# HGRN layer, sparse attention layer, two convolutional FFNs and final norm

A Trainium2 kernel in Tile, and a series of changes to it. Each change is traced through the code, then its result is given.

The kernel keeps the residual stream in `hT` and runs an HGRN recurrence, an FFN, a top-128 sparse attention layer and a second FFN over 512 tokens. Each projection operand is split into a high and a low F32R part, and `mm3` sums three products in PSUM banks drawn from one tag of eight. Python generators interleave the work: `weave` advances a main generator and spends its cost on the generators in `side`, so side work is placed between the steps of the projections, while TensorE is scheduled by hand. Weights stream through three-slot tags, the gain-scaled input lives in four slots of tag "x" that the attention's `px` tiles later share, and the relative bias passes through the DRAM tile `Z`. Tracked tile accesses become semaphores that order the engines and DMAs, and a tile's slot passes on once its last accessor is done.

## The inputs

The reference program's inputs, by name, type and shape:

~~~text
x: float32 [1, 512, 1024]
attn_norm: float32 [2, 1024]
ffn_norm: float32 [2, 1024]
hgrn_w_in: float32 [1, 1024, 4096]
hgrn_w_out: float32 [1, 1024, 1024]
hgrn_gate_norm: float32 [1, 128]
hgrn_lower_bounds: float32 [1, 1024]
dsa_w_in: float32 [1, 1024, 1864]
dsa_w_out: float32 [1, 1024, 1024]
rel_bias: float32 [32, 16]
ffn_w_up: float32 [2, 1024, 5632]
ffn_conv_w: float32 [2, 3, 5632]
ffn_conv_b: float32 [2, 5632]
ffn_w_down: float32 [2, 2816, 1024]
final_norm: float32 [1024]
~~~

## The kernel

This version passes the check below.

~~~python
from contextlib import ExitStack
import concourse.bass as bass
import concourse.tile as tile
from concourse import mybir
from concourse._compat import with_exitstack
from concourse.masks import make_identity
F32 = mybir.dt.float32
F32R = mybir.dt.float32r
BF16 = mybir.dt.bfloat16
U8 = mybir.dt.uint8
AF = mybir.ActivationFunctionType
ALU = mybir.AluOpType
PSUM = bass.MemoryType.PSUM
DRAM = bass.MemoryType.DRAM
P = 128
D = 1024
T = 512
KB = D // P
TT = T // P
EPS = 1e-6
NEG = -1e30
TINY = 1e-30
DFF = 2816
FB = DFF // P
NH = 8
AH = 16
BAND = 384
LEVELS = (4, 8, 16)
REL_BUCKETS = 32
REL_MAX = 128
START, RATE, LEV = 3.8, 0.55, 1.25
class Halves:
    def __getitem__(self, at):
        p, k, c = at
        n = KB // 2
        if isinstance(k, slice):
            return self.tiles[k.start // n][p, k.start % n:k.start % n + k.stop - k.start, c]
        return self.tiles[k // n][p, k % n, c]
@with_exitstack
def trunk(ctx: ExitStack, tc: tile.TileContext, xT, vecs, convs, hgrn_w_in, hgrn_w_out, dsa_w_in, dsa_w_out,
          rel_bias, ffn_w_up, ffn_w_down, c_masks, c_onehot, out, dbg=None, stop=99):
    nc = tc.nc
    dbg = dbg or {}
    ctx.enter_context(tc.manual_schedule(engines={mybir.EngineType.PE}))
    const = ctx.enter_context(tc.tile_pool(name="const", bufs=1))
    wraw = ctx.enter_context(tc.tile_pool(name="wraw", bufs=3))
    wsp = ctx.enter_context(tc.tile_pool(name="wsp", bufs=3))
    ps = ctx.enter_context(tc.tile_pool(name="ps", bufs=8, space=PSUM))
    dram = ctx.enter_context(tc.tile_pool(name="dram", bufs=1, space=DRAM))
    def bank(name):
        return ps.tile([P, 512], F32, name=name, tag="bank")
    def show(key, ap):
        if key in dbg:
            nc.sync.dma_start(dbg[key], ap)
    xp = ctx.enter_context(tc.tile_pool(name="xp", bufs=1))
    hT = xp.tile([P, KB, T], F32, name="hT")
    xs = ctx.enter_context(tc.tile_pool(name="xs", bufs=4))
    xh, xl = Halves(), Halves()
    def new_x():
        for x in (xh, xl):
            x.tiles = [xs.tile([P, KB // 2, T], F32R, name="x", tag="x") for _ in range(2)]
    new_x()
    nrm = ctx.enter_context(tc.tile_pool(name="nrm", bufs=2))
    cols = const.tile([P, 49], F32, name="cols")
    nc.scalar.dma_start(cols, vecs)
    gn_col = cols[:, 48:49]
    ident = const.tile([P, P], F32, name="ident")
    make_identity(nc, ident)
    convc = const.tile([P, 2, 4, 2 * FB], F32, name="convc")
    ones = const.tile([P, 2], F32, name="ones")
    nc.vector.memset(ones, 1.0)
    warm = const.tile([P, 2], F32, name="warm")
    nc.scalar.activation(warm, ones, AF.Exp)
    half = const.tile([P, 4], F32, name="half")
    nc.gpsimd.memset(half, -0.5)
    ones_r = const.tile([P, P], F32R, name="ones_r")
    nc.vector.memset(ones_r.bitcast(F32), 1.0)
    wb = bank("wb")
    for _ in range(8):
        nc.tensor.matmul(wb, ones_r, ones_r[:, None, :].to_broadcast([P, 4, P]), start=True, stop=True)
    rstd_c = const.tile([P, TT], F32, name="rstd_c")
    rstd_r = const.tile([P, T], F32, name="rstd_r")
    far = const.tile([P, AH], F32, name="far")
    sqa = const.tile([P, T], F32, name="sqa")
    Z = dram.tile([AH, BAND], F32, name="Z")
    def gain(base, k):
        return cols[:, base + k:base + k + 1]
    def late_constants():
        yield 6.0
        raw = wraw.tile([P, 1024], F32, name="wr", tag="wr")
        mk = raw[:, :len(LEVELS) * P + 192]
        nc.scalar.dma_start(mk, c_masks)
        nc.vector.tensor_copy(masks, mk[:, 192:].rearrange("p (l t) -> p l t", t=P))
        for i in range(3):
            nc.vector.tensor_copy(pairs[:, i], mk[:, None, i * 64:i * 64 + 64].to_broadcast([P, TT, 64]))
        nc.scalar.dma_start(convc.rearrange("p l w b -> p (l w b)"), convs)
        nc.scalar.dma_start(far, bass.AP(tensor=rel_bias.tensor, offset=rel_bias.offset + (REL_BUCKETS - 1) * AH,
                                         ap=[[0, P], [1, AH]]))
        rb, oneh = raw[:REL_BUCKETS, 1000:1000 + AH], raw[:REL_BUCKETS, 576:576 + BAND]
        nc.scalar.dma_start(rb, rel_bias)
        nc.scalar.dma_start(oneh, c_onehot)
        yield 6.0
        pz = bank("pz")
        nc.tensor.matmul(pz[:AH, :BAND], rb, oneh, start=True, stop=True)
        bz = mk[:AH, :BAND]
        nc.vector.memset(bz, -NEG)
        nc.scalar.activation(bz[:, 127:383], pz[:AH, :256][:, ::-1], AF.Copy, scale=-1.0)
        nc.scalar.dma_start(Z, bz)
    def split_gain(base, k):
        nc.scalar.activation(xh[:, k, :], hT[:, k, :], AF.Copy, scale=gain(base, k))
        nc.vector.scalar_tensor_tensor(xl[:, k, :], hT[:, k, :], gain(base, k), xh[:, k, :].bitcast(F32),
                                       op0=ALU.mult, op1=ALU.subtract)
    lo_engine = [nc.vector]
    def split(dst_h, dst_l, src, lo=nc.vector, hi=None):
        if hi:
            hi.tensor_copy(dst_h, src)
        else:
            nc.scalar.activation(dst_h, src, AF.Copy)
        lo.tensor_tensor(dst_l, src, dst_h.bitcast(F32), op=ALU.subtract)
    def wunit(src, nk, n, first=False, dst=None):
        raw = wraw.tile([P, 1024], F32, name="wr", tag="wr")
        rv = raw[:, :nk * n].rearrange("p (k n) -> p k n", k=nk)
        nc.sync.dma_start(rv, src.rearrange("(k p) n -> p k n", p=P))
        if dst:
            hi, lo = (a.rearrange("p a b -> p (a b)") for a in dst)
        else:
            hi = wsp.tile([P, 1024], F32R, name="whi", tag="whi")
            lo = wsp.tile([P, 1024], F32R, name="wlo", tag="wlo")
        split(hi[:, :nk * n], lo[:, :nk * n], raw[:, :nk * n], lo_engine[0], nc.vector if first else None)
        return (hi[:, :nk * n].rearrange("p (k n) -> p k n", k=nk),
                lo[:, :nk * n].rearrange("p (k n) -> p k n", k=nk))
    def mm3(o, ah, al, bh, bl, start, stop):
        nc.tensor.matmul(o, ah, bh, start=start, stop=False)
        nc.tensor.matmul(o, ah, bl, start=False, stop=False)
        nc.tensor.matmul(o, al, bh, start=False, stop=stop)
    def proj_T(w, c0, n=P, hook=None):
        wh, wl = wunit(w[:, c0:c0 + n], KB, n)
        o = bank("pj")
        for k in range(KB):
            mm3(o[:n], wh[:, k, :], wl[:, k, :], xh[:, k, :], xl[:, k, :], k == 0, k == KB - 1)
            yield 0.65
            if hook and k in hook:
                hook[k]()
        return o
    side, done = [], set()
    def add_side(gen, rate=1.0):
        side.append([gen, rate, 0.0])
    def step(e):
        c = next(e[0], None)
        if c is None:
            side.remove(e)
        else:
            e[2] -= c
    def weave(gen):
        for c in gen:
            for e in list(side):
                e[2] += c * e[1]
                while e in side and e[2] > 0:
                    step(e)
    def drain(until=lambda: False):
        while side and not until():
            step(side[0])
            side.append(side.pop(0)) if side else None
    def square(n, pool=None):
        if n == 0:
            nc.scalar.activation(sqa, hT[:, n, :], AF.Square)
        else:
            sq = pool.tile([P, T], F32, name="sq", tag="tmp", bufs=3) if pool else nrm.tile([P, T], F32, name="sq", bufs=1)
            nc.scalar.activation(sq, hT[:, n, :], AF.Square)
            (nc.gpsimd if pool else nc.vector).tensor_tensor(sqa, sqa, sq, op=ALU.add)
    def after_block(base, n):
        if base is not None:
            split_gain(base, n)
        square(n)
        if base is None:
            add_side(turn_out(n))
    def turn_out(n):
        nc.scalar.activation(hT[:, n, :], hT[:, n, :], AF.Copy, scale=gain(40, n))
        yield 4.0 + 1.2 * (n % 4)
        pt = bank("pt")
        for t in range(TT):
            nc.tensor.transpose(pt[:, t * P:(t + 1) * P], hT[:, n, t * P:(t + 1) * P], ident)
        nc.scalar.activation(hT[:, n, :], pt, AF.Copy)
        yield 0.5
    def norm_chain(wait=3.6):
        norms.append(0)
        yield wait
        pq = bank("pq")
        nc.tensor.matmul(pq, ones_r.bitcast(F32), sqa, start=True, stop=True)
        dg = nrm.tile([P, T], F32, name="sq", bufs=1).rearrange("p (a b) -> p a b", b=P)
        ms = nrm.tile([P, TT], F32, name="ms")
        nc.vector.tensor_tensor(dg, pq.rearrange("p (a b) -> p a b", b=P),
                                ident[:, None, :].to_broadcast([P, TT, P]), op=ALU.mult)
        nc.vector.reduce_sum(ms, dg, axis=mybir.AxisListType.X)
        nc.vector.tensor_scalar(ms, ms, 1.0 / D, EPS, op0=ALU.mult, op1=ALU.add)
        nc.gpsimd.tensor_tensor(rstd_c, ms, half, op=ALU.pow)
        yield 4.2
        pr = bank("pr")
        for t in range(TT):
            nc.tensor.transpose(pr[:, t * P:(t + 1) * P], rstd_c[:, t:t + 1].to_broadcast([P, P]), ident)
        nc.scalar.activation(rstd_r, pr, AF.Copy)
        done.add(f"rows{len(norms)}")
    norms = []
    def rows():
        assert f"rows{len(norms)}" in done
        return rstd_r
    def out_proj(w, nk, bh, bl, base, need=None, pre=(), groups=((0, 4), (4, 2), (6, 1), (7, 1))):
        pre = list(pre)
        for n0, nn in groups:
            acc = [bank("px") for _ in range(nn)]
            step_k = 8 // nn
            for k0 in range(0, nk, step_k):
                kn = min(step_k, nk - k0)
                wh, wl = pre.pop(0) if pre else wunit(w[k0 * P:(k0 + kn) * P, n0 * P:(n0 + nn) * P], kn, nn * P)
                for kk in range(kn):
                    k = k0 + kk
                    if need:
                        need(k)
                    for n in range(nn):
                        mm3(acc[n], wh[:, kk, n * P:(n + 1) * P], wl[:, kk, n * P:(n + 1) * P],
                            bh[:, k, :], bl[:, k, :], k == 0, k == nk - 1)
                        yield 0.65
            for n in range(nn):
                nc.vector.tensor_tensor(hT[:, n0 + n, :], acc[n], hT[:, n0 + n, :], op=ALU.add)
                after_block(base, n0 + n)
    def last_blocks(w, nk, bh, bl):
        parts = []
        for hf in range(2):
            cs = slice(hf * 256, hf * 256 + 256)
            acc = [bank("px")[:, :256] for _ in range(2)]
            for n in range(2):
                for k0 in range(0, nk, 4):
                    kn = min(4, nk - k0)
                    if hf == n == 0:
                        i = len(parts)
                        at_ = (xh[:, 2 * i:2 * i + 2, :], xl[:, 2 * i:2 * i + 2, :]) if i < 4 else None
                        parts.append(wunit(w[k0 * P:(k0 + kn) * P, 6 * P:], kn, 2 * P, dst=at_))
                    wh, wl = parts[k0 // 4]
                    for kk in range(kn):
                        k = k0 + kk
                        mm3(acc[n], wh[:, kk, n * P:(n + 1) * P], wl[:, kk, n * P:(n + 1) * P],
                            bh[:, k, cs], bl[:, k, cs], k == 0, k == nk - 1)
                        yield 0.33
                add_side(leave(hf, n, acc[n], cs))
    leaving = {}
    def leave(hf, n, acc, cs):
        h, s2 = hT[:, 6 + n, cs], nrm.tile([P, T], F32, name="sq", bufs=1)[:, :256]
        nc.vector.tensor_tensor(h, acc, h, op=ALU.add)
        nc.scalar.activation(s2, h, AF.Square)
        nc.vector.tensor_scalar(h, h, gain(40, 6 + n), None, op0=ALU.mult)
        if n == 0:
            nc.vector.tensor_tensor(sqa[:, cs], sqa[:, cs], s2, op=ALU.add)
            leaving[hf] = bank("pt").rearrange("p (n t d) -> p t n d", t=2, n=2)
            pq = [bank("pq") for _ in range(2)]
            leaving["pq", hf] = pq
        pt, pq = leaving[hf], leaving["pq", hf]
        yield 2.0
        for t in range(2):
            ts_ = slice(t * P, (t + 1) * P)
            nc.tensor.matmul(pq[t][:, :1], s2[:, ts_] if n else sqa[:, cs][:, ts_], ones[:, 0:1],
                             start=n == 0, stop=n == 1)
        for t in range(2):
            nc.tensor.transpose(pt[:, t, n], h[:, t * P:(t + 1) * P], ident)
        if n == 0:
            return
        ms = nrm.tile([P, TT], F32, name="ms")
        for t in range(2):
            nc.vector.tensor_scalar(ms[:, t:t + 1], pq[t][:, :1], 1.0 / D, EPS, op0=ALU.mult, op1=ALU.add)
        nc.gpsimd.tensor_tensor(rstd_c[:, :2], ms[:, :2], half[:, :2], op=ALU.pow)
        hv = hT.rearrange("p n (t d) -> p t n d", t=TT)
        yield 0.5
        for t in range(2):
            sc_, tt = rstd_c[:, t:t + 1], 2 * hf + t
            nc.vector.tensor_scalar(hv[:, tt, :6], hv[:, tt, :6], sc_, None, op0=ALU.mult)
            nc.scalar.activation(hv[:, tt, 6:], pt[:, t], AF.Copy, scale=sc_)
            nc.sync.dma_start(out[0, tt * P:(tt + 1) * P, :].rearrange("p (n d) -> p n d", d=P), hv[:, tt])
    def ffn(l, next_base):
        with tc.tile_pool(name=f"ff{l}", bufs=1) as fp, tc.tile_pool(name=f"fw{l}", bufs=2) as fw:
            ah = fp.tile([P, FB, T], F32R, name="ah")
            al = fp.tile([P, FB, T], F32R, name="al")
            ub = [fp.tile([P, T + 2], F32, name=f"ub{i}") for i in range(4)]
            for u in ub:
                nc.gpsimd.memset(u[:, 0:2], 0.0)
            def conv(o, b, i):
                u = ub[i]
                nc.vector.tensor_tensor(u[:, 2:], o, rows(), op=ALU.mult)
                c = fw.tile([P, T], F32, name="c", bufs=4)
                cc = [convc[:, l, w, b:b + 1] for w in range(4)]
                nc.scalar.activation(c, u[:, 2:], AF.Identity, scale=cc[2], bias=cc[3])
                nc.vector.scalar_tensor_tensor(c, u[:, 1:T + 1], cc[1], c, op0=ALU.mult, op1=ALU.add)
                nc.vector.scalar_tensor_tensor(c, u[:, 0:T], cc[0], c, op0=ALU.mult, op1=ALU.add)
                return c
            def finish(j, pg, pu):
                g = conv(pg, j, (2 * j) % 4)
                nc.scalar.activation(g, g, AF.Silu)
                u = conv(pu, FB + j, (2 * j + 1) % 4)
                nc.vector.tensor_tensor(g, g, u, op=ALU.mult)
                split(ah[:, j, :], al[:, j, :], g)
            def up():
                pend = None
                for j in range(FB):
                    pg = yield from proj_T(ffn_w_up[l], j * P)
                    if pend:
                        finish(*pend)
                    pu = yield from proj_T(ffn_w_up[l], DFF + j * P)
                    pend = (j, pg, pu)
                yield 0
                finish(*pend)
            add_side(norm_chain())
            weave(up())
            assert not side
            if next_base is None:
                weave(out_proj(ffn_w_down[l], FB, ah, al, None, groups=((0, 4), (4, 2))))
                weave(last_blocks(ffn_w_down[l], FB, ah, al))
            else:
                weave(out_proj(ffn_w_down[l], FB, ah, al, next_base))
    w_in = hgrn_w_in[0]
    sh = ctx.enter_context(ExitStack())
    hg = sh.enter_context(tc.tile_pool(name="hg", bufs=1))
    hw = sh.enter_context(tc.tile_pool(name="hw", bufs=2))
    masks = hg.tile([P, len(LEVELS), P], U8, name="masks")
    pairs = hg.tile([P, 3, TT, 64], U8, name="pairs")
    vN = hg.tile([P, TT, D], F32, name="vN")
    oh = hg.tile([P, NH, T], F32R, name="oh")
    ol = hg.tile([P, NH, T], F32R, name="ol")
    lb_e = hg.tile([P, NH], F32, name="lb_e")
    lb = hg.tile([P, NH], F32, name="lb")
    omlb = hg.tile([P, NH], F32, name="omlb")
    lbr = hg.tile([P, NH], F32, name="lbr")
    bl = cols[:, 32:40]
    def lower_bound():
        nc.vector.tensor_tensor(lb_e, bl, bl, op=ALU.subtract)
        nc.scalar.activation(lb_e, lb_e, AF.Exp)
        nc.vector.reciprocal(lbr, lb_e)
        nc.vector.tensor_tensor(lb_e, lb_e, lbr, op=ALU.mult)
        nc.vector.tensor_tensor(lb, lb_e, lb_e, op=ALU.subtract)
        nc.vector.tensor_scalar(omlb, lb, -1.0, 1.0, op0=ALU.mult, op1=ALU.add)
    def values(half_):
        acc = [bank("pn") for _ in range(TT)]
        hs = slice(half_ * 512, half_ * 512 + 512)
        k0 = 0
        for nk in ((1, 1, 1, 1, 2, 2) if half_ == 0 else (2, 2, 2, 2)):
            if half_ == 0:
                nc.sync.dma_start(hT[:, k0:k0 + nk, :], xT[:, k0:k0 + nk, :])
            c0 = 2 * D + half_ * 512
            wh, wl = wunit(w_in[k0 * P:(k0 + nk) * P, c0:c0 + 512], nk, 512, half_ == 0 and k0 == 0)
            for kk in range(nk):
                k = k0 + kk
                if half_ == 0:
                    split_gain(0, k)
                    square(k, pool=hw)
                ts_ = [slice(t * P, (t + 1) * P) for t in range(TT)]
                if half_ == 0 and k == 0:
                    for i, (x_, w_) in enumerate(((xh, wh), (xh, wl), (xl, wh))):
                        for t in range(TT):
                            nc.tensor.matmul(acc[t], x_[:, k, ts_[t]], w_[:, kk, :], start=i == 0, stop=False)
                    yield 2.6
                    continue
                for t in range(TT):
                    mm3(acc[t], xh[:, k, ts_[t]], xl[:, k, ts_[t]], wh[:, kk, :], wl[:, kk, :],
                        k == 0, k == KB - 1)
                    yield 0.65
            k0 += nk
        if half_ == 0:
            add_side(norm_chain(2.5))
            add_side(late_constants())
        for t in range(TT):
            if half_ == 0:
                continue
            nc.scalar.activation(vN[:, t, hs], acc[t], AF.Copy, scale=rstd_c[:, t:t + 1])
        if half_ == 0:
            vacc.extend(acc)
    vacc = []
    def values_out():
        for t in range(TT):
            nc.scalar.activation(vN[:, t, :512], vacc[t], AF.Copy, scale=rstd_c[:, t:t + 1])
    heads = {}
    def fq(h):
        hs = slice(h, h + 1)
        pf = yield from proj_T(w_in, D + h * P)
        f = hw.tile([P, T], F32, name="f", bufs=3)
        k = hw.tile([P, T], F32, name="k", bufs=3)
        def forget():
            fr = hw.tile([P, T], F32, name="fr", tag="tmp", bufs=3)
            nc.vector.tensor_tensor(fr, pf, rows(), op=ALU.mult)
            nc.scalar.activation(f, fr, AF.Sigmoid)
            nc.scalar.activation(k, fr, AF.Sigmoid, scale=-1.0)
            nc.vector.tensor_scalar(f, f, omlb[:, hs], lb[:, hs], op0=ALU.mult, op1=ALU.add)
            nc.vector.tensor_scalar(f, f, TINY, None, op0=ALU.max)
            nc.vector.tensor_scalar(k, k, omlb[:, hs], None, op0=ALU.mult)
            if h == 0:
                values_out()
        pq = yield from proj_T(w_in, h * P, hook={3: forget})
        q = hw.tile([P, T], F32, name="q", bufs=3)
        nc.vector.tensor_tensor(q, pq, rows(), op=ALU.mult)
        heads[h] = [q, f, k]
    def gate(h):
        pg = yield from proj_T(w_in, 3 * D + h * P)
        g = hw.tile([P, T], F32, name="g")
        nc.vector.tensor_tensor(g, pg, rows(), op=ALU.mult)
        gs = hw.tile([P, T], F32, name="gs", tag="tmp", bufs=3)
        nc.scalar.activation(gs, g, AF.Sigmoid)
        nc.gpsimd.tensor_tensor(g, g, gs, op=ALU.mult)
        heads[h].append(g)
    def recur(h):
        q, f, k = heads[h]
        Sd = hw.tile([P, TT, P], F32, name="Sd")
        S1 = hw.tile([P, 2, P], F32, name="S1")
        S2 = hw.tile([P, 2, 256], F32, name="S2")
        qf = hw.tile([P, T], F32, name="qf")
        nc.vector.tensor_tensor(qf, q, f, op=ALU.mult)
        w = [hw.tile([P, T], F32, name=f"w{i}", tag="tmp", bufs=3) for i in range(3)]
        q2, k2, f2 = (a.rearrange("p (n two) -> p n two", two=2) for a in (qf, k, f))
        q4, k4 = (a.rearrange("p (n four) -> p n four", four=4) for a in (qf, k))
        ftree = hw.tile([P, T], F32, name="ftree")
        nc.gpsimd.tensor_tensor(w[1][:, :256], k2[:, :, 0], q2[:, :, 1], op=ALU.mult)
        nc.vector.tensor_tensor(ftree[:, :256], f2[:, :, 0], f2[:, :, 1], op=ALU.mult)
        nc.vector.tensor_tensor(w[0], q, k, op=ALU.mult)
        nc.vector.tensor_tensor(q2[:, :, 1], q2[:, :, 1], f2[:, :, 0], op=ALU.mult)
        nc.vector.tensor_tensor(k2[:, :, 0], k2[:, :, 0], f2[:, :, 1], op=ALU.mult)
        for i, o in ((0, w[1][:, 256:]), (1, w[2][:, :256])):
            nc.gpsimd.tensor_tensor(o.rearrange("p (n two) -> p n two", two=2), q4[:, :, 2:],
                                    k4[:, :, i:i + 1].to_broadcast([P, P, 2]), op=ALU.mult)
        trees = [ftree[:, :256], 256]
        def decay(m):
            if 2 * m >= T:
                return
            ft, off = trees
            nb = T // (2 * m)
            fv = ft.rearrange("p (n two) -> p n two", two=2)
            qv = qf.rearrange("p (n two m) -> p n two m", two=2, m=m)
            kv = k.rearrange("p (n two m) -> p n two m", two=2, m=m)
            nc.vector.tensor_tensor(qv[:, :, 1, :], qv[:, :, 1, :],
                                    fv[:, :, 0:1].to_broadcast([P, nb, m]), op=ALU.mult)
            nc.vector.tensor_tensor(kv[:, :, 0, :], kv[:, :, 0, :],
                                    fv[:, :, 1:2].to_broadcast([P, nb, m]), op=ALU.mult)
            if 4 * m < T:
                nft = ftree[:, off:off + nb]
                nc.vector.tensor_tensor(nft, fv[:, :, 0], fv[:, :, 1], op=ALU.mult)
                trees[:] = [nft, off + nb]
        wp = []
        for i, n in enumerate((512, 512, 256)):
            wh = hw.tile([P, n], F32R, name=f"wh{i}", bufs=1)
            wl = hw.tile([P, n], F32R, name=f"wl{i}", bufs=1)
            split(wh, wl, w[i][:, :n], nc.gpsimd)
            wp.append((wh, wl))
        yield START if h else 6.0
        decay(2)
        pd = [bank("pd")[:, :n] for n in (512, 512, 256)]
        for i in range(3):
            nc.tensor.matmul(pd[i], ones_r, wp[i][0], start=True, stop=False)
            nc.tensor.matmul(pd[i], ones_r, wp[i][1], start=False, stop=True)
        yield 1.1
        nc.vector.tensor_tensor(Sd, pd[0].rearrange("p (a b) -> p a b", b=P),
                                ident[:, None, :].to_broadcast([P, TT, P]), op=ALU.mult)
        Sf = Sd.rearrange("p a b -> p (a b)")
        pm = [pairs[:, i].rearrange("p a b -> p (a b)") for i in range(3)]
        nc.vector.copy_predicated(Sf.rearrange("p (n two) -> p n two", two=2)[:, :, 1], pm[0], pd[1][:, :256])
        for i, o in ((1, pd[1][:, 256:]), (2, pd[2])):
            nc.vector.copy_predicated(Sf.rearrange("p (n four) -> p n four", four=4)[:, :, 2:],
                                      pm[i].rearrange("p (n two) -> p n two", two=2),
                                      o.rearrange("p (n two) -> p n two", two=2))
        m = 4
        while m < T:
            pl = bank("pl")
            plv = pl.rearrange("p (a b) -> p a b", b=P)
            if m < 32:
                for t in range(TT):
                    ts_ = slice(t * P, (t + 1) * P)
                    nc.tensor.matmul(pl[:, ts_], k[:, ts_], qf[:, ts_], start=True, stop=True)
            elif m < 128:
                qc = qf.rearrange("p (i n two m) -> p i n two m", i=2, two=2, m=m)
                for i in range(2):
                    nc.tensor.matmul(pl[:, i * P:(i + 1) * P], kc[:, i * P:(i + 1) * P], qc[:, i, :, 1, :],
                                     start=True, stop=True)
            elif m == 128:
                for i in range(2):
                    nc.tensor.matmul(pl[:, i * P:(i + 1) * P], k[:, 2 * i * P:(2 * i + 1) * P],
                                     qf[:, (2 * i + 1) * P:(2 * i + 2) * P], start=True, stop=True)
            else:
                for i in range(2):
                    nc.tensor.matmul(pl[:, i * 256:(i + 1) * 256], k[:, i * P:(i + 1) * P],
                                     qf[:, 256:], start=True, stop=True)
            yield LEV
            decay(m)
            if m in (16, 32):
                kc = hw.tile([P, 256], F32, name="kc")
                nc.scalar.activation(kc.rearrange("p (n m) -> p n m", m=2 * m),
                                     k.rearrange("p (n two m) -> p n two m", two=2, m=2 * m)[:, :, 0, :], AF.Copy)
            if m in LEVELS:
                nc.vector.copy_predicated(
                    Sd, masks[:, LEVELS.index(m), None, :].to_broadcast([P, TT, P]), plv)
            elif m < 128:
                n = P // (2 * m)
                for r in range(P // m):
                    tl, s0 = r // n, r % n * 2 * m
                    nc.scalar.activation(Sd[s0:s0 + m, tl::2, s0 + m:s0 + 2 * m],
                                         plv[r * m:(r + 1) * m, :2, r * m:(r + 1) * m], AF.Copy)
            elif m == 128:
                nc.scalar.activation(S1, plv[:, :2], AF.Copy)
            else:
                nc.scalar.activation(S2, pl.rearrange("p (a b) -> p a b", b=256), AF.Copy)
            m *= 2
        yield 0
        po = bank("po")
        hs = slice(h * P, (h + 1) * P)
        for t in range(TT):
            for s in range(t + 1):
                if s == t:
                    st = Sd[:, t, :]
                elif s // 2 == t // 2:
                    st = S1[:, s // 2, :]
                else:
                    st = S2[:, s, (t - 2) * P:(t - 1) * P]
                nc.tensor.matmul(po[:, t * P:(t + 1) * P], st, vN[:, s, hs], start=s == 0, stop=s == t)
            yield 0.22 * (t + 1)
        sq = hw.tile([P, P], F32, name="sqo")
        so = hw.tile([P, TT], F32, name="so")
        for t in range(TT):
            nc.scalar.activation(sq, po[:, t * P:(t + 1) * P], AF.Square, accum_out=so[:, t:t + 1])
        nc.gpsimd.tensor_scalar(so, so, 1.0 / P, EPS, op0=ALU.mult, op1=ALU.add)
        ro = hw.tile([P, TT], F32, name="ro")
        nc.gpsimd.tensor_tensor(ro, so, half, op=ALU.pow)
        y = hw.tile([P, TT, P], F32, name="y")
        for t in range(TT):
            nc.scalar.activation(y[:, t, :], po[:, t * P:(t + 1) * P], AF.Copy, scale=ro[:, t:t + 1])
        yield 3.0
        while len(heads[h]) < 4:
            yield 0.3
        pt = bank("pt")
        for t in range(TT):
            nc.tensor.transpose(pt[:, t * P:(t + 1) * P], y[:, t, :], ident)
        yield 0.5
        g = heads.pop(h)[3]
        nc.vector.scalar_tensor_tensor(g, pt, gn_col, g, op0=ALU.mult, op1=ALU.mult)
        split(oh[:, h, :], ol[:, h, :], g)
        done.add(h)
    lower_bound()
    weave(values(0))
    weave(fq(0))
    add_side(recur(0), RATE)
    weave(fq(1))
    add_side(recur(1), RATE)
    weave(gate(0))
    weave(values(1))
    for h in range(2, NH):
        weave(fq(h))
        add_side(recur(h), RATE if h < NH - 1 else RATE + 0.2)
        weave(gate(h - 1))
    weave(gate(NH - 1))
    def need(k):
        drain(lambda: k in done)
    weave(out_proj(hgrn_w_out[0], KB, oh, ol, 16, need))
    assert not side
    show("oh", oh.bitcast(F32))
    sh.close()
    show("h1", hT)
    if stop <= 1:
        return
    ffn(0, 8)
    show("h2", hT)
    if stop <= 2:
        return
    w_in = dsa_w_in[0]
    O_K, O_V, O_QI = D, D + P, D + 2 * P
    O_KI = O_QI + 512
    with ExitStack() as sx:
        ds_ = sx.enter_context(tc.tile_pool(name="ds", bufs=1))
        bias = ds_.tile([P, AH, T], F32, name="bias")
        qh = ds_.tile([P, KB, T], F32R, name="qh")
        ql = ds_.tile([P, KB, T], F32R, name="ql")
        kh = [ds_.tile([P, T], F32R, name=f"kh{i}") for i in range(2)]
        kl = [ds_.tile([P, T], F32R, name=f"kl{i}") for i in range(2)]
        rows2 = (slice(0, 64), slice(64, 128))
        def stack(b, src, lo):
            a, c = qh[:, b, :], ql[:, b, :]
            top_, bot = rows2
            nc.scalar.activation(a[top_], src[top_], AF.Copy)
            nc.scalar.activation(c[bot], src[bot], AF.Copy)
            lo.tensor_tensor(a[bot], src[top_], a[top_].bitcast(F32), op=ALU.subtract)
            lo.tensor_tensor(c[top_], src[bot], c[bot].bitcast(F32), op=ALU.subtract)
        vf = ds_.tile([P, TT, 2, 192], F32, name="vf")
        sel = [None] + [ds_.tile([P, (t + 1) * P], BF16, name=f"sel{t}") for t in range(1, TT)]
        identb = ds_.tile([P, P], BF16, name="identb")
        wN = ds_.tile([P, TT, 8], F32, name="wN")
        scs = ds_.tile([P, 9 * P], F32, name="scs")
        sc = [None, scs[:, 7 * P:], scs[:, 4 * P:7 * P], scs[:, :4 * P]]
        m8 = ds_.tile([P, TT, 8], F32, name="m8")
        with ExitStack() as sy:
            iy = sx.enter_context(tc.tile_pool(name="iy", bufs=1))
            ix = sy.enter_context(tc.tile_pool(name="ix", bufs=1))
            ki_h = ix.tile([P, T], F32R, name="ki_h")
            ki_l = ix.tile([P, T], F32R, name="ki_l")
            def scaled(o, n=P, c=1.0):
                tmp = iy.tile([P, T], F32, name="tmp")
                if n < P:
                    nc.vector.tensor_tensor(tmp[:n], o[:n], rows()[:n], op=ALU.mult)
                    return tmp
                nc.scalar.activation(tmp[:n], o[:n], AF.Copy, scale=c)
                nc.gpsimd.tensor_tensor(tmp[:n], tmp[:n], rows()[:n], op=ALU.mult)
                return tmp
            kw = []
            def kw_evac(o):
                tmp = scaled(o, 72)
                for r in (slice(0, 64), slice(64, 128)):
                    nc.scalar.activation(ki_h[r], tmp[:64], AF.Copy)
                nc.vector.tensor_tensor(ki_l[:64], tmp[:64], ki_h[:64].bitcast(F32), op=ALU.subtract)
                nc.vector.tensor_tensor(ki_l[64:], tmp[:64], ki_h[:64].bitcast(F32), op=ALU.subtract)
                kw.append(tmp)
            def kw_weights():
                tmp = kw.pop()
                pw = bank("pw")
                for t in range(TT):
                    nc.tensor.transpose(pw[:, t * 72:(t + 1) * 72], tmp[:72, t * P:(t + 1) * P], ident[:72, :72])
                for t in range(TT):
                    nc.vector.tensor_scalar(wN[:, t, :], pw[:, t * 72 + 64:(t + 1) * 72], 8 ** -0.5 * 64 ** -0.5,
                                            rstd_c[:, t:t + 1], op0=ALU.mult, op1=ALU.mult)
            def setup():
                yield 7.0
                nc.vector.tensor_copy(identb, ident)
                nc.gpsimd.memset(vf, 0.0)
                for h in range(0, AH, 4):
                    nc.scalar.activation(bias[:, h:h + 4, :256], far[:, h:h + 4, None].to_broadcast([P, 4, 256]),
                                         AF.Copy, scale=-1.0)
                    back = ix.tile([P, 4, 256], F32, name="back", bufs=2)
                    nc.sync.dma_start(back, bass.AP(tensor=Z.tensor, offset=Z.offset + h * BAND,
                                                    ap=[[1, P], [BAND, 4], [1, 256]]))
                    nc.scalar.activation(bias[:, h:h + 4, 256:], back[:, :, ::-1], AF.Copy)
                    yield 3.0
            def head_in():
                pk = yield from proj_T(w_in, O_KI, 72)
                for b in range(4):
                    o = yield from proj_T(w_in, O_QI + b * P,
                                          hook=({7: lambda: kw_evac(pk)}, {2: kw_weights}, None, None)[b])
                    lo_engine[0] = nc.gpsimd
                    stack(4 + b, o, nc.vector)
            def dots():
                for t in range(1, TT):
                    w = (t + 1) * P
                    ts_ = slice(t * P, (t + 1) * P)
                    for b in range(4):
                        o = [bank("pi") for _ in range(2)]
                        for k_ in (ki_h, ki_l):
                            for e in range(2):
                                nc.tensor.matmul(o[e][:, :w], (qh, ql)[e][:, 4 + b, ts_], k_[:, :w],
                                                 start=k_ is ki_h, stop=k_ is ki_l)
                        yield 0.22 * (t + 1)
                        for e in range(2):
                            i = 2 * b + e
                            if i == 0:
                                nc.vector.tensor_scalar(sc[t], o[e][:, :w], 0.0, wN[:, t, 0:1],
                                                        op0=ALU.max, op1=ALU.mult)
                            else:
                                r_ = ix.tile([P, T], F32, name="relu", bufs=2)
                                nc.scalar.activation(r_[:, :w], o[e][:, :w], AF.Relu)
                                nc.vector.scalar_tensor_tensor(sc[t], r_[:, :w], wN[:, t, i:i + 1], sc[t],
                                                               op0=ALU.mult, op1=ALU.add)
                    nc.gpsimd.affine_select(sc[t][:, w - P:], sc[t][:, w - P:], pattern=[[-1, P]], base=0,
                                            channel_multiplier=1, compare_op=ALU.is_ge, fill=NEG)
                    done.add(f"sc{t}")
                    if t == 1:
                        add_side(top((1,)), 0.4)
            def top(ts):
                while any(f"sc{t}" not in done for t in ts):
                    yield 0.5
                for r in range(16):
                    for t in ts:
                        nc.vector.max(m8[:, t, :], sc[t])
                    for t in ts:
                        nc.vector.match_replace(sc[t], m8[:, t, :], sc[t], -3e38)
                    yield sum(2 * (0.065 + (t + 1) * P / 960) for t in ts)
                for t in ts:
                    nc.vector.tensor_scalar(sel[t], sc[t], -2e38, -NEG, op0=ALU.is_gt, op1=ALU.mult)
                    done.add(f"sel{t}")
                if 3 not in ts:
                    add_side(top((2, 3)), 0.55)
            def k_out(pk):
                tmp = scaled(pk)
                for g in range(2):
                    r, r_ = rows2[g], rows2[1 - g]
                    split(kh[g][r], kl[g][r], tmp[r], nc.gpsimd)
                    nc.scalar.activation(kh[g][r_], kh[g][r].bitcast(F32), AF.Copy)
                    nc.scalar.activation(kl[g][r_], kl[g][r].bitcast(F32), AF.Copy)
            def v_out():
                tmp = kw.pop()
                pt = bank("pt")
                for s in range(TT):
                    nc.tensor.transpose(pt[:, s * P:(s + 1) * P], tmp[:, s * P:(s + 1) * P], ident)
                nc.scalar.activation(vf[:, :, :, 64:128], pt.rearrange("p (s g c) -> p s g c", s=TT, g=2), AF.Copy)
            def rest_in():
                pk = yield from proj_T(w_in, O_K)
                pv = yield from proj_T(w_in, O_V, hook={3: lambda: k_out(pk)})
                for b in range(KB):
                    lo_engine[0] = nc.vector if b >= 6 else nc.gpsimd
                    o = yield from proj_T(w_in, b * P, hook={3: lambda: kw.append(scaled(pv)), 7: v_out}
                                          if b == 0 else None)
                    tmp = scaled(o, P, -0.125)
                    stack(b, tmp, nc.gpsimd)
                    done.add(f"q{b}")
                done.add("q8")
            add_side(norm_chain())
            add_side(setup())
            weave(head_in())
            add_side(dots(), 1.0)
            rest = rest_in()
            for c in rest:
                weave([c])
                if "q1" in done and "sc3" in done:
                    break
        at = sx.enter_context(tc.tile_pool(name="at", bufs=2))
        probs = {}
        def masked(b, e):
            return scs[:, e * T:e * T + T]
        def mask3(b):
            if b < KB and f"m{b}" not in done:
                done.add(f"m{b}")
                for e in range(2):
                    nc.gpsimd.tensor_tensor(masked(b, e), bias[:, 2 * b + e, :], sel[3], op=ALU.add)
        def scores(u):
            hf, b = u
            g = b // 4
            tiles = (2 * hf, 2 * hf + 1)
            if hf == 0:
                pb = [bank("pl") for _ in range(2)]
                ps_ = {(t, e): pb[e][:, t * 256:t * 256 + 256] for t in tiles for e in range(2)}
            else:
                ps_ = {}
            mn = [at.tile([P, 2], F32, name="mn", bufs=6) for e in range(2)]
            L = [[None, None], [None, None]]
            def products(t):
                w = (t + 1) * P
                wp = max(w, 256)
                ts_ = slice(t * P, t * P + P)
                if hf:
                    for e in range(2):
                        ps_[t, e] = bank("pl")
                if t == 3:
                    mask3(b)
                elif t:
                    for e in range(2):
                        nc.tensor.matmul(ps_[t, e][:, :w], identb, sel[t], start=True, stop=False)
                for k_ in (kh, kl):
                    for e in range(2):
                        nc.tensor.matmul(ps_[t, e][:, :wp], (qh, ql)[e][:, b, ts_], k_[g][:, :wp],
                                         start=t in (0, 3) and k_ is kh, stop=k_ is kl)
            def biased(j, t):
                w = (t + 1) * P
                for e in range(2):
                    L[e][j] = at.tile([P, 384 + j * P], F32, name=f"L{j}", bufs=4)
                    nc.vector.tensor_tensor_reduce(L[e][j][:, :w], ps_[t, e][:, :w],
                                                   masked(b, e) if t == 3 else bias[:, 2 * b + e, (3 - t) * P:],
                                                   scale=1.0,
                                                   scalar=3e38, op0=ALU.add, op1=ALU.min,
                                                   accum_out=mn[e][:, j:j + 1])
            for j, t in enumerate(tiles):
                products(t)
                if hf:
                    biased(j, t)
                yield (0.47, 0.66, 0.87, 0.92)[t]
            if hf == 0:
                for j, t in enumerate(tiles):
                    biased(j, t)
            sm = at.tile([P, 2, 2], F32, name="sm", bufs=4)
            rs = at.tile([P, 2, 2, 64], F32, name="rs", bufs=4)
            for e in range(2):
                for j, t in enumerate(tiles):
                    l = L[e][j][:, :(t + 1) * P]
                    nc.scalar.activation(l, l, AF.Exp, bias=mn[e][:, j:j + 1], scale=-1.0, accum_out=sm[:, j, e:e + 1])
            nc.vector.reciprocal(rs, sm[:, :, :, None].to_broadcast([P, 2, 2, 64]))
            probs[u] = L, rs
            if {"sel3", "q8"} <= done:
                later = [c for f, c in units[units.index(u) + 1:] if f]
                mask3(later[0] if later else KB)
        def mixv(u):
            hf, b = u
            kv = b // 4
            L, rs = probs.pop(u)
            ns = 2 * hf + 1
            n = (ns + 1) * 256
            px = xs.tile([P, 2, n], F32, name=f"px{hf}", tag="x")
            for e in range(2):
                for s0 in range(0, ns + 1, 2):
                    pt = bank("pt")
                    for s in (s0, s0 + 1):
                        for j in range(2):
                            if s < ns or j == 1:
                                c = (s - s0) * 256 + (j * P if s < ns else 0)
                                nc.tensor.transpose(pt[:, c:c + P], L[e][j][:, s * P:(s + 1) * P], ident)
                    if s0 + 1 == ns:
                        nc.tensor.transpose(pt[:, 384:], rs[:, e].rearrange("p a b -> p (a b)"), ident)
                    nc.scalar.activation(px[:, e, s0 * 256:s0 * 256 + 512], pt, AF.Copy)
                    yield 0.45
            yield None
            o = bank("pav")
            for e in range(2):
                c = slice(64, 192) if e == 0 else slice(0, 128)
                for s in range(ns):
                    nc.tensor.matmul(o[:, :256], vf[:, s, kv, c], px[:, e, s * 256:s * 256 + 256],
                                     start=e == 0 and s == 0, stop=False)
                    yield 0.43
                nc.tensor.matmul(o[:, P:256], vf[:, ns, kv, c], px[:, e, n - 256:n - P], start=False, stop=e == 1)
                yield 0.22
            c = slice(hf * 256, hf * 256 + 256)
            on = at.tile([P, 2, P], F32, name="on", bufs=2)
            nc.vector.tensor_tensor(on, o[:, :256].rearrange("p (a b) -> p a b", b=P), px[:, :, n - P:], op=ALU.mult)
            split(qh[:, b, c], ql[:, b, c], on.rearrange("p a b -> p (a b)"))
        units = [(0, b) for b in range(6)]
        for b in range(KB):
            units += [(1, b)] + ([(0, 6 + b)] if b < 2 else [])
        DEPTH = 2
        def attend():
            late = ()
            for i in range(-DEPTH, len(units) + 1):
                if i == 0:
                    while "q8" not in done:
                        yield 0.3
                    yield 5.0
                m = mixv(units[i]) if 0 <= i < len(units) else iter(())
                for c in m:
                    if c is None:
                        break
                    yield c
                if i == len(units) - 1:
                    prefetch()
                if i + DEPTH < len(units):
                    hf, b = units[i + DEPTH]
                    while ("sel3" if hf else "sel1") not in done or f"q{KB if hf else min(b + 2, KB)}" not in done:
                        yield 0.3
                    yield from scores((hf, b))
                yield from late
                late = ()
                if i >= 0 and i < len(units):
                    if units[i][0]:
                        late = m
                    else:
                        yield from m
        pre = []
        def prefetch():
            pre.append(wunit(dsa_w_out[0][:2 * P, :4 * P], 2, 4 * P))
            pre.append(wunit(dsa_w_out[0][2 * P:4 * P, :4 * P], 2, 4 * P))
        att = attend()
        add_side(att, 1.5)
        weave(rest)
        lo_engine[0] = nc.vector
        side[:] = [e for e in side if e[0] is not att]
        weave(att)
        assert not side
        show("oT", qh.bitcast(F32))
        new_x()
        weave(out_proj(dsa_w_out[0], KB, qh, ql, 24, pre=pre))
    show("h3", hT)
    if stop <= 3:
        return
    ffn(1, None)
    drain()
def laid_out(i):
    import numpy as np
    rows = [i["attn_norm"].reshape(-1, P), i["ffn_norm"].reshape(-1, P), i["hgrn_lower_bounds"].reshape(-1, P),
            i["final_norm"].reshape(-1, P), i["hgrn_gate_norm"].reshape(-1, P)]
    conv = np.concatenate([i["ffn_conv_w"], i["ffn_conv_b"][:, None]], 1).reshape(-1, P)
    a = {"xT": i["x"][0].T.reshape(KB, P, T).transpose(1, 0, 2), "vecs": np.concatenate(rows).T, "convs": conv.T}
    for n in ("hgrn_w_in", "hgrn_w_out", "dsa_w_in", "dsa_w_out", "rel_bias", "ffn_w_up", "ffn_w_down"):
        a[n] = i[n]
    return {n: np.ascontiguousarray(v) for n, v in a.items()}
def constants():
    import math
    import numpy as np
    i = np.arange(P)
    masks = np.zeros((P, len(LEVELS), P), np.float32)
    for l, m in enumerate(LEVELS):
        s, t = i[:, None] // m, i[None, :] // m
        masks[:, l, :] = (s % 2 == 0) & (t == s + 1)
    s, t = i[:, None], i[None, :]
    later = t // 4 * 4
    pairs = [(s == t - 1)[:, 1::2]] + [(s == later + n)[:, t[0] % 4 >= 2] for n in range(2)]
    masks = np.concatenate(pairs + [masks.reshape(P, -1)], 1).astype(np.float32)
    rel = 255 - np.arange(BAND)
    n = np.maximum(rel, 0)
    half = REL_BUCKETS // 2
    large = half + (np.log(np.maximum(n, half) / half) / math.log(REL_MAX / half) * (REL_BUCKETS - half)).astype(np.int64)
    bucket = np.where(n < half, n, np.minimum(large, REL_BUCKETS - 1))
    onehot = (bucket[None, :] == np.arange(REL_BUCKETS)[:, None]).astype(np.float32)
    return {"c_masks": masks, "c_onehot": onehot}
def kernel(**inputs):
    import numpy as np
    import concourse.bacc as bacc
    from concourse.bass_utils import run_bass_kernel_spmd
    nc = bacc.Bacc("TRN2", target_bir_lowering=False, num_devices=1)
    arrays, args = {}, []
    for name, a in {**laid_out({n: np.asarray(v) for n, v in inputs.items()}), **constants()}.items():
        arrays[f"in_{name}_dram"] = a
        args.append(nc.dram_tensor(f"in_{name}_dram", a.shape, mybir.dt.from_np(a.dtype), kind="ExternalInput").ap())
    args.append(nc.dram_tensor("out_0_dram", (1, T, D), F32, kind="ExternalOutput").ap())
    with tile.TileContext(nc) as tc:
        trunk(tc, *args)
    r = run_bass_kernel_spmd(nc, [arrays], core_ids=[0])
    return r.results[0]["out_0_dram"]
~~~

## The check

Each version is built for the chip and then run in the instruction-level simulator with its race detector on. The run must end, and the outputs must be finite and agree with the reference within bounds. A version can fail by a data race (a PSUM bank conflict among them), a semaphore race, a deadlock, NaN or inf, wrong values, a read of memory that it has not written, or a refusal by the build. The simulator fills memory that was never written with NaN and refuses most reads of bytes that still belong to an earlier tile. Tile gives a tile its slot at its first write; tiles of one tag take their slots in the order in which the code first writes them, while other ready work may be reordered; a deadlock over slots is found when the kernel is built.

## Change 1, to the kernel above

~~~diff
--- before.py
+++ after.py
@@ -82,7 +82,7 @@
     rstd_r = const.tile([P, T], F32, name="rstd_r")
     far = const.tile([P, AH], F32, name="far")
     sqa = const.tile([P, T], F32, name="sqa")
-    Z = dram.tile([AH, BAND], F32, name="Z")
+    Z = dram.tile([AH, P, BAND], F32, name="Z")
     def gain(base, k):
         return cols[:, base + k:base + k + 1]
     def late_constants():
@@ -103,9 +103,9 @@
         pz = bank("pz")
         nc.tensor.matmul(pz[:AH, :BAND], rb, oneh, start=True, stop=True)
         bz = mk[:AH, :BAND]
-        nc.vector.memset(bz, -NEG)
-        nc.scalar.activation(bz[:, 127:383], pz[:AH, :256][:, ::-1], AF.Copy, scale=-1.0)
-        nc.scalar.dma_start(Z, bz)
+        nc.vector.tensor_scalar(bz[:, :256], pz[:AH, :256], -1.0, None, op0=ALU.mult)
+        nc.vector.memset(bz[:, 256:], -NEG)
+        nc.scalar.dma_start(Z, bz[:, None, :].to_broadcast([AH, P, BAND]))
     def split_gain(base, k):
         nc.scalar.activation(xh[:, k, :], hT[:, k, :], AF.Copy, scale=gain(base, k))
         nc.vector.scalar_tensor_tensor(xl[:, k, :], hT[:, k, :], gain(base, k), xh[:, k, :].bitcast(F32),
~~~

The change gives `Z` the shape `[AH, P, BAND]`, fills `bz` with the negated scores in unreversed order followed by `-NEG`, and stores `P` copies of each head's row. Two things are to be checked: whether the reads into `back`, with head step `BAND`, reach each head's own row of `Z`, and whether the column order in `bz` agrees with the reversal in `back[:, :, ::-1]`.

The heads' rows now start `P * BAND` = 49152 elements apart in `Z`, each in 128 equal copies. The load still starts at `Z.offset + h * BAND` with `ap=[[1, P], [BAND, 4], [1, 256]]`, so head n reads from n·384, at most 15·384. Those are copies 0 to 15 of head 0, and all sixteen heads receive head 0's row.

`bias` column 256 + j on partition p takes `back` column 255 - j, which is row column p + 255 - j. Row column x below 256 holds the value for distance 255 - x, and the rest hold `-NEG`. The distance delivered is therefore j - p, where query p and key j of this window are 128 + p - j apart. `-NEG` falls on j < p instead of j > 128 + p.

Query tile 0 adds no `sel` and uses `bias[:, 2 * b + e, (3 - t) * P:]`, that is j from 128 to 255, never below p. Its causal mask is gone, and query 0 mixes 128 keys where it may see one. Neither fault stops the run; both end in wrong output, the second already in row 0.

Verdict: it gives wrong values.

Result: the version gave wrong values.

~~~text
output 0 (1, 512, 1024): relative error 1.292e-01 (under 2e-2 is asked for); farthest at (0, 0, 885): 1.8256906270980835 for -0.8469237685203552
~~~

## Change 2, to the kernel above

~~~diff
--- before.py
+++ after.py
@@ -777,7 +777,7 @@
             L, rs = probs.pop(u)
             ns = 2 * hf + 1
             n = (ns + 1) * 256
-            px = xs.tile([P, 2, n], F32, name=f"px{hf}", tag="x")
+            px = at.tile([P, 2, n], F32, name=f"px{hf}", bufs=2)
             for e in range(2):
                 for s0 in range(0, ns + 1, 2):
                     pt = bank("pt")
~~~

The change takes the `px` tiles in `mixv` from the pool `at`, with two buffers for each of `px0` and `px1`, instead of from `xs` under tag "x". Two things are to be checked: whether two buffers per name cover the units whose `px` is live at once through `late` in `attend`, and whether SBUF holds the enlarged `at` beside every other pool open then.

In `attend`, a unit with `hf` 0 finishes its `mixv` in its own iteration through `yield from m`, so one `px0` is live at a time. A unit with `hf` 1 is left in `late`, and its products follow in the next iteration, after the next unit's `px` has been written. Two `px1` are live at once, and a third is first written only after the first's matmuls. Two buffers per name are enough.

`px0` is 2 × 512 F32, 4 KiB per partition, and `px1` is 2 × 1024, 8 KiB, so two of each add 24 KiB to `at`. That pool already holds `L0` 6, `L1` 8, `rs` 4 and `on` 2 KiB with about 0.3 for the ten padded `mn` and `sm` tiles, which makes 44.3 KiB.

Also open are `ds` with 85.25 KiB, `xs` 32, `wsp` 24, `xp` 16, `wraw` 12, `const` 6.8, `nrm` 2.1 and `iy` 2, about 180 KiB. The Trainium skill's SBUF page gives about 208 KiB usable per partition. Less than 28 KiB remains, `xs` gives nothing back, and `at` cannot be placed; the build refuses it.

Verdict: the build refuses it.

Result: the version was refused by the build.

~~~text
ValueError: Not enough space for pool "at" with 44.3125 kb per partition, max_allocated=0 in MemoryType.SB. There was 27.75 kb per partition left
  Pool allocated at kernel.py:710
  line 895, in kernel: trunk(tc, *args)
~~~

## Change 3, to the kernel above

~~~diff
--- before.py
+++ after.py
@@ -82,7 +82,7 @@
     rstd_r = const.tile([P, T], F32, name="rstd_r")
     far = const.tile([P, AH], F32, name="far")
     sqa = const.tile([P, T], F32, name="sqa")
-    Z = dram.tile([AH, BAND], F32, name="Z")
+    Z = dram.tile([AH, P, BAND], F32, name="Z")
     def gain(base, k):
         return cols[:, base + k:base + k + 1]
     def late_constants():
@@ -103,9 +103,9 @@
         pz = bank("pz")
         nc.tensor.matmul(pz[:AH, :BAND], rb, oneh, start=True, stop=True)
         bz = mk[:AH, :BAND]
-        nc.vector.memset(bz, -NEG)
-        nc.scalar.activation(bz[:, 127:383], pz[:AH, :256][:, ::-1], AF.Copy, scale=-1.0)
-        nc.scalar.dma_start(Z, bz)
+        nc.vector.tensor_scalar(bz[:, :256], pz[:AH, :256], -1.0, None, op0=ALU.mult)
+        nc.vector.memset(bz[:, 256:], -NEG)
+        nc.scalar.dma_start(Z, bz[:, None, :].to_broadcast([AH, P, BAND]))
     def split_gain(base, k):
         nc.scalar.activation(xh[:, k, :], hT[:, k, :], AF.Copy, scale=gain(base, k))
         nc.vector.scalar_tensor_tensor(xl[:, k, :], hT[:, k, :], gain(base, k), xh[:, k, :].bitcast(F32),
@@ -617,15 +617,14 @@
                                             rstd_c[:, t:t + 1], op0=ALU.mult, op1=ALU.mult)
             def setup():
                 yield 7.0
+                nc.sync.dma_start(bias[:, :, 256:],
+                                  bass.AP(tensor=Z.tensor, offset=Z.offset + 127,
+                                          ap=[[BAND - 1, P], [P * BAND, AH], [1, 256]]))
                 nc.vector.tensor_copy(identb, ident)
                 nc.gpsimd.memset(vf, 0.0)
                 for h in range(0, AH, 4):
                     nc.scalar.activation(bias[:, h:h + 4, :256], far[:, h:h + 4, None].to_broadcast([P, 4, 256]),
                                          AF.Copy, scale=-1.0)
-                    back = ix.tile([P, 4, 256], F32, name="back", bufs=2)
-                    nc.sync.dma_start(back, bass.AP(tensor=Z.tensor, offset=Z.offset + h * BAND,
-                                                    ap=[[1, P], [BAND, 4], [1, 256]]))
-                    nc.scalar.activation(bias[:, h:h + 4, 256:], back[:, :, ::-1], AF.Copy)
                     yield 3.0
             def head_in():
                 pk = yield from proj_T(w_in, O_KI, 72)
~~~

The change stores `P` unreversed copies of each head's bias row in `Z`, and replaces the four `back` loads and their reversing copies by one skewed DMA into `bias[:, :, 256:]`. Two things are to be checked: whether the step `BAND - 1` from offset 127 gives each partition and head the values the reversed `back` gave, and whether that DMA is ordered after the write of `Z` and before the reads of `bias`.

Row r of head h in `Z` begins at 49152h + 384r and holds `bz`: minus `pz` in columns 0 to 255 and `-NEG` in 256 to 383, all written. The DMA reads 127 + 383p + 49152h + j, which is row p, column 127 - p + j. That column lies between 0 and 382, so no run leaves its row. `-NEG` begins at j = 129 + p. The reversed `back` gave `bz` column p + 255 - j, which held minus `pz` column 382 - (p + 255 - j) = 127 - p + j, and `-NEG` below column 127, again from j = 129 + p. The values agree.

The store of `Z` belongs to `late_constants`, which has ended by the first `assert not side`; the tracked access to `Z` makes the DMA wait for the store's completion. `head_in` spends five projections of 8 × 0.65, 26 units, and `setup` needs 7 + 4·3 = 19. It is finished before `attend` is added, so `biased` and `mask3` follow the write and wait for it. The `far` fill touches only columns `:256`. Both places hold.

Verdict: it passes the check.

Result: the version passed the check.
